# A change to a kernel

A Trainium2 kernel in Tile. Each change is traced through the code before it is run; then its result is given, and at the end why.

## The inputs

From the reference program:

~~~python
D_MODEL = 1024
BATCH = 1
SEQ = 256
DEPTH = 1
GRID_W = 64
CTX_LEN = 256
HEAD_DIM = 64
A_HEADS = 8
A_KV_HEADS = 2
A_GROUP = A_HEADS // A_KV_HEADS
A_WIDTH = A_HEADS * HEAD_DIM
B_HEADS = 4
B_V_DIM = 2 * HEAD_DIM
B_WIDTH = B_HEADS * B_V_DIM
N_BRANCH = 2
A_Q_COLS = A_HEADS * HEAD_DIM
A_KV_COLS = A_KV_HEADS * HEAD_DIM
B_QK_COLS = B_HEADS * 2 * HEAD_DIM
IN_SPLIT = [A_Q_COLS, A_KV_COLS, A_KV_COLS, B_QK_COLS, B_QK_COLS, B_WIDTH, D_MODEL, D_MODEL]
IN_COLS = sum(IN_SPLIT)
IN_OFFSETS = [int(v) for v in np.cumsum(IN_SPLIT)[:-1]]
ROPE_THETA = 10000.0
AXIS_PAIRS = HEAD_DIM // 4
Q_BLOCK = 128
N_EXPERTS = 32
TOP_K = 4
D_EXPERT = D_MODEL
SWIGLU_LIMIT = 7.0
SWIGLU_ALPHA = 1.702
MOE_BLOCK = 128
N_MOD = 6
EPS = 1e-6
SUBLN_EPS = 1e-5
N_HEADS_SB = 8
N_HEADS_FOX = 8
N_HEADS_MOBA = 8
BRANCH_WIDTH = 8 * HEAD_DIM
N_BRANCH_2 = 3
D_FF = 4 * D_MODEL
MOBA_BLOCK = 256
MOBA_TOPK = 3
MOBA_Q_CHUNK = 32
RMS_EPS = 1e-6
NEG_INF = -1e30
FORGET_BIAS_INIT = 2.0
def setup_inputs(seed=0):
    out = dict(first_inputs(seed))
    for name, value in second_inputs(seed + 1).items():
        if name != "x":
            out[name + "_2"] = value
    return out
def setup_inputs(seed=0):
    import zlib
    import numpy as np
    out = dict(_drawn_inputs(seed))
    spreads = {}
    factors = {'norm_attn': 4.557,
     'q_norm_a': 8.0,
     'k_norm_a': 8.0,
     'q_norm_b': 6.902,
     'k_norm_b': 7.443,
     'lambda_q1': 4.374,
     'lambda_q2': 181.104,
     'lambda_k2': 4.676,
     'subln_b': 3.871,
     'router_b': 3.994,
     'b_gate': 8.0,
     'b_up': 8.0,
     'b_down': 8.0,
     'norm_mix_2': 4.473,
     'norm_mlp_2': 9.299,
     'norm_final_2': 19.997}
    for name, (base, spread) in spreads.items():
        noise = np.random.default_rng([zlib.crc32(name.encode()), seed]).standard_normal(out[name].shape)
        drawn = base * np.exp(spread * noise) if base else spread * noise
        out[name] = __import__('jax').numpy.asarray(drawn.astype(out[name].dtype))
    for name, factor in factors.items():
        out[name] = (out[name] * factor).astype(out[name].dtype)
    return out
~~~

## The kernel

This version passes the check below. Parts that the changes do not touch are left out, as marked.

~~~python
from contextlib import ExitStack, nullcontext
import numpy as np
import concourse.bass as bass
import concourse.tile as tile
from concourse import mybir
F32 = mybir.dt.float32
F32R = mybir.dt.float32r
BF = mybir.dt.bfloat16
I32 = mybir.dt.int32
U32 = mybir.dt.uint32
AF = mybir.ActivationFunctionType
OP = mybir.AluOpType
AX = mybir.AxisListType
PSUM = bass.MemoryType.PSUM
D = 1024
T = 256
NE = 32
CAP = 64
NPAIR = NE // 2
# ... lines 20 to 26 stand in the diff
    ident = np.eye(128, dtype=np.float32)
    inv = (1.0 / (np.float32(10000.0) ** (np.arange(16, dtype=np.float32) / np.float32(16)))).astype(np.float32)
    tok = np.arange(T)
# ... lines 30 to 35 left out
    rope = np.concatenate([cos[:128], cos[128:], sin[:128], sin[128:]], axis=1)
# ... lines 37 to 42 left out
    moe = np.concatenate([iota, eid, base], axis=1)
    after = (p[:, None] > p[None, :]).astype(np.float32)
# ... lines 45 to 53 left out
    bf = mybir.dt.np(BF)
    return {
        "k_ident": ident,
        "k_rope": np.ascontiguousarray(rope, dtype=np.float32),
        "k_moe": np.ascontiguousarray(moe, dtype=np.float32),
# ... lines 59 to 65 left out
def build(tc, I, out):
    nc = tc.nc
    V, S, G, PE = nc.vector, nc.scalar, nc.gpsimd, nc.tensor
    es = ExitStack()
    def pool(name, bufs=1, st=None, **kw):
        return (st or es).enter_context(tc.tile_pool(name=name, bufs=bufs, **kw))
# ... lines 72 to 75 left out
    ring = pool("ring", bufs=SLOTS)
# ... lines 77 to 79 left out
    sl = {k: I[k][0] for k in (
# ... lines 81 to 83 left out
        src = [p for p, n in scratch[tag] for _ in range(n)]
# ... lines 85 to 95 left out
        def tile(self, shape, dt, name, tag):
            self.n += 1
            o = 1024 * (self.n % 2)
            return self.t[:shape[0], o:o + shape[1]]
    specs = []
    def feat(ap, c0, n):
        return ap[:, c0:c0 + n].rearrange("(j p) n -> p j n", p=128)
    def add(key, src, parts=1):
        def load(t):
            v = t[:, :].rearrange("p (k n) -> p k n", n=src.shape[2])
            n = src.shape[1] // parts
            for k in range(parts):
                nc.sync.dma_start(out=v[:, n * k:n * k + n], in_=src[:, n * k:n * k + n])
        specs.append((key, load))
    def add_cols(key, w, c0, ada=(0, 0)):
        src = feat(w, c0, 512)
# ... lines 112 to 116 left out
        src = w[r0:r0 + 512].rearrange("(k p) n -> p k n", p=128)
# ... lines 118 to 123 left out
        for _ in range(n):
# ... lines 125 to 162 left out
    add_cols(("wo", 0), sl["w_out"], 0)
    add_cols(("wo", 1), sl["w_out"], 512)
    def add_exp(nm, p):
        for jj in range(4):
            for ab in range(2):
                src = sl["w_" + nm][2 * p + ab][256 * jj:256 * jj + 256].rearrange("(p e) n -> p (e n)", e=2)
                def load(t, src=src):
                    nc.sync.dma_start(out=t[:, :], in_=src)
                specs.append(((nm, p, jj, ab), load))
    def add_last(h):
        for jh in range(2):
            for ab in range(2):
                src = sl["w_down"][2 * NPAIR - 2 + ab][512 * jh:512 * jh + 512, 512 * h:512 * h + 512]
# ... lines 176 to 180 left out
                specs.append((("down", NPAIR - 1, h, jh, ab), load))
# ... lines 182 to 188 left out
    for n, c0 in (("a", 0), ("b", 1536), ("c", 3080)):
        add_cols(("k2", n), sl["w_in_2"], c0 + 512)
        add_cols(("q2", n), sl["w_in_2"], c0)
        add_cols(("v2", n), sl["w_in_2"], c0 + 1024)
    for n in range(3):
        for h in range(2):
            add_cols(("g2", n, h), sl["w_in_2"], 4616 + 1024 * n + 512 * h)
        add_rows(("br", n), sl["w_branch_2"][n], 0)
    add_cols(("wo2", 0), sl["w_out_2"], 0)
    add_cols(("wo2", 1), sl["w_out_2"], 512)
    for c in range(9):
        if c < 8:
            add_cols(("fu", c), sl["w_up_2"], 512 * c)
        if c > 0:
            add_rows(("fd", c - 1), sl["w_down_2"], 512 * (c - 1))
    nxt = [0]
# ... lines 205 to 226 stand in the diff
        fill()
    def big(name):
        return ring.tile([128, 2048], F32, name=name, tag="w")
# ... lines 230 to 238 left out
    for c in range(9):
        if c < 8:
            dense_keys.append(("fu", c))
        if c > 0:
            dense_keys.append(("fd", c - 1))
    quarters = []
    half_order = [("qa", 0), ("qb", 0), ("kva", 0), ("qa", 1), ("kva", 1), ("qb", 1)]
    for key, hq in half_order + [(key, h) for key in ["kb"] + dense_keys[4:] for h in range(2)]:
        for q in (2 * hq, 2 * hq + 1):
            if key == "kva":
                quarters.append(((key, 0), q * 512, 512, q == 3))
            else:
                quarters.append(((key, q // 2), (q % 2) * 1024, 1024, q % 2 == 1))
# ... lines 252 to 256 left out
    def ensure_split(upto):
        while nsplit[0] < min(upto, limit[0]):
            i = nsplit[0]
            key, o, n, last = quarters[i]
            if key not in live:
                break
            t = live[key]
# ... lines 264 to 267 left out
            with tc.issue_after(split_after[1].ins) if split_after[1] else nullcontext():
                V.tensor_tensor(r32(wl[:, :n]), t[:, o:o + n], wh[:, :n], op=OP.subtract)
# ... lines 270 to 274 left out
    bg = []
    def pump(n=1):
        for _ in range(n):
# ... lines 278 to 288 left out
    def done_quarter():
        key = quarters[qi[0]][0]
        last = quarters[qi[0]][3]
# ... lines 292 to 299 left out
    def mm3_pair(ops, first=True, last=True):
# ... lines 301 to 303 left out
    def dense_tok(key, stats, ps, n, steps=1, qs=range(4), packed=False):
# ... lines 305 to 316 left out
    def dense_feat(key, hi, lo, ps, steps=1, qs=range(4)):
# ... lines 318 to 334 left out
        def tl(nm, dt=F32):
            return (early[0] if len(dims) > 2 else small).tile(dims, dt, name=nm, tag=f"{nm}{len(dims)}")
        m, i, y, t = tl("rs_m"), tl("rs_i", I32), tl("rs_y"), tl("rs_t")
        V.tensor_scalar(out=m, in0=ss, scalar1=scale, scalar2=eps, op0=OP.mult, op1=OP.add)
        V.tensor_scalar(out=i, in0=m.bitcast(I32), scalar1=1, scalar2=None, op0=OP.logical_shift_right)
        V.tensor_scalar(out=y.bitcast(I32), in0=i, scalar1=-1.0, scalar2=float(0x5F3759DF), op0=OP.mult, op1=OP.add)
        V.tensor_scalar(out=m, in0=m, scalar1=-0.5, scalar2=None, op0=OP.mult)
# ... lines 342 to 353 left out
        for _ in range(3):
# ... lines 355 to 366 left out
    kh = keep.tile([128, 512], BF, name="kh")
    identb, strict_b, ones_b = kh[:, 0:128], kh[:, 128:256], kh[:, 256:384]
    b3 = {nm: keep.tile([96, D], BF, name=nm + "3") for nm in ("b_gate", "b_up")}
# ... lines 370 to 372 left out
    def keep_warm(n, inst):
        t = bank("b", shape=(128, 256))
        with tc.issue_after(inst.ins):
            for _ in range(n):
                PE.matmul(t, ones_b, kh[:, 0:256], start=True, stop=True)
    def part_sq(parts, tt, h, src, junk=None):
        if junk is None:
            junk = scr([128, 1024], "junk", "wh")
        S.activation(r32(junk[:, :src.shape[1]]), src, AF.Square, accum_out=parts[:, tt, h:h + 1])
    def new_parts():
        return small.tile([128, 2, 2], F32, name="parts", tag="parts")
    def part_rstd(parts, out=None):
        ss = small.tile([128, 2], F32, name="ss", tag="ss")
        V.tensor_tensor(ss, parts[:, :, 0], parts[:, :, 1], op=OP.add)
        return rsqrt(ss, 2, 1.0 / D, 1e-6, out)
# ... lines 388 to 392 left out
    def feat_split(g, gcol, hi, lo):
        ps = bank("a", shape=(128, 2, T))
        transposed(ps, 2 * g, x_sb)
        for j in (2 * g, 2 * g + 1):
            aj = gcol[:, j:j + 1]
            last = S.activation(r32(hi[:, j]), ps[:, j % 2], AF.Copy, scale=aj)
            V.scalar_tensor_tensor(out=r32(lo[:, j]), in0=ps[:, j % 2], scalar=aj, in1=hi[:, j],
                                   op0=OP.mult, op1=OP.subtract)
        return last
    def row_sq(src):
        ss = small.tile([128, 2], F32, name="ss", tag="ss")
        for tt in range(2):
            junk = scr([128, 1024], "junk", "wh")
            last = S.activation(r32(junk), src[:, tt], AF.Square, accum_out=ss[:, tt:tt + 1])
        return ss, last
    last_v = [None]
    def feat_norm(xn, a, b, hi, lo, tmp_pool, groups, eng):
        for g in groups:
# ... lines 411 to 417 stand in the diff
                                            scalar2=b[:, j:j + 1], op0=OP.mult, op1=OP.add)
                eng.tensor_tensor(r32(lo[:, j]), tmp, hi[:, j], op=OP.subtract)
        return last
# ... lines 421 to 425 left out
    def split_out(hi, lo, src, scale=None):
        if scale is None:
            S.activation(r32(hi), src, AF.Copy)
            V.tensor_tensor(r32(lo), src, hi, op=OP.subtract)
        else:
            S.activation(r32(hi), src, AF.Copy, scale=scale)
            V.scalar_tensor_tensor(out=r32(lo), in0=src, scalar=scale, in1=hi, op0=OP.mult, op1=OP.subtract)
# ... lines 433 to 440 stand in the diff
        hi_t = p1.tile([128, 8, T], F32, name="hi_t")
        lo_t = p1.tile([128, 8, T], F32, name="lo_t")
        ga_b = p1.tile([128, D], F32, name="ga_b")
        rwa = p1.tile([128, 8, 32], F32, name="rwa")
        rw = p1.tile([128, 8, 32], F32, name="rw")
        rbr = p1.tile([1, 32], F32, name="rbr")
        xc = big3("xc", 2)
        rows = scr([96, 128], "rows", "wl")
        nc.sync.dma_start(out=x_sb, in_=sl["x"].rearrange("(t p) d -> p t d", p=128))
        nc.scalar.dma_start(out=ident, in_=I["k_ident"])
        for k, nm in enumerate(("c", "c_ctx", "norm_attn", "norm_mlp", "norm_mix_2", "norm_mlp_2", "b_ada")):
            src = I[nm]
# ... lines 453 to 457 left out
        for k, src in enumerate((I["b_ada"][:, 3072:4096], I["b_ada"][:, 4096:5120], I["norm_mlp"])):
            nc.scalar.dma_start(out=rows_p[4 * k:4 * k + 4], in_=src.rearrange("o (j p) -> (o j) p", p=256))
        set_room(5)
        nc.sync.dma_start(out=xc, in_=sl["ctx"].rearrange("(t p) d -> p t d", p=128))
# ... lines 462 to 464 left out
        set_room(8)
# ... lines 466 to 471 left out
        cols_p = p1.tile([128, 3, 2, 2, 2], F32, name="cols_p")
        V.tensor_copy(cols_p.rearrange("p k h b e -> p e (k h b)"), ps)
        ada_s = p1.tile([128, 8, 32], F32, name="ada_s")
        V.memset(ada_s, 0.0)
        sg = fnp.tile([128, 16], F32, name="sg", tag="sg")
        S.activation(sg, cols[:, 0:16], AF.Exp, scale=-1.0)
        V.tensor_scalar(out=sg, in0=sg, scalar1=1.0, scalar2=None, op0=OP.add)
        V.reciprocal(sg, sg)
        for r in range(2):
            V.tensor_tensor(ada_s[:, :, r], cols[:, 8 * r:8 * r + 8], sg[:, 8 * r:8 * r + 8], op=OP.mult)
        xn = big3("xn", 2)
        rx = rsqrt(row_sq(x_sb)[0], 2, 1.0 / D, 1e-6)
# ... lines 484 to 491 stand in the diff
                nc.gpsimd.dma_start(out=gains[:, k], in_=I[nm].to_broadcast([128, 64]))
        one_row = ones[:, 0:32]
        ada_queue = [(g, k) for g in (1, 2) for k in range(8)]
        mod0 = p1.tile([128, 2, 8, 2], F32, name="mod0")
        last_ab = [None]
        def ada_first(s):
            ps = bank("b", shape=(128, 256))
            for kk in range(4):
                w = live[("ada", 0, s, kk)].rearrange("p (k f n) -> p k f n", k=2, f=2)
# ... lines 501 to 508 left out
            mrow = p1.tile([128, 512], F32, name="mrow", tag="mrow")
            V.tensor_copy(mrow[:, 0:256], ps)
            pt = bank("b", shape=(128, 2, 128))
            for i in range(2):
                PE.transpose(pt[:, i], mrow[:, 128 * i:128 * i + 128], ident)
            v = pt.rearrange("p i (f q r) -> p f q i r", f=2, q=2)
# ... lines 515 to 520 left out
            for r in range(2):
                V.scalar_tensor_tensor(out=ab[:, 2 * r, js], in0=mod0[:, 1, js, r], scalar=1.0,
                                       in1=cols[:, 16 + 4 * s:20 + 4 * s], op0=OP.add, op1=OP.mult)
                last_ab[0] = V.tensor_copy(ab[:, 2 * r + 1, js], mod0[:, 0, js, r])
        def ada_one():
            g, j = ada_queue.pop(0)
            w = live[("ada", g, j)]
# ... lines 528 to 541 left out
            mrow = p1.tile([128, 512], F32, name="mrow", tag="mrow")
            V.tensor_copy(mrow, ps)
            pt = bank("b", shape=(128, 4, 128))
            for i in range(4):
                PE.transpose(pt[:, i], mrow[:, 128 * i:128 * i + 128], ident)
            bias = cols[:, 48 + 16 * g:64 + 16 * g].rearrange("p (c i) -> p i c", c=4)
            V.tensor_tensor(mod[:, g], pt.rearrange("p i (c r) -> p i c r", r=32)[:, :, :, 0:2],
# ... lines 549 to 554 left out
            for h in range(2):
                V.tensor_tensor(abp[:, 2 - g, h], v[:, h], cols_p[:, g - 1, h], op=OP.add)
            if g == 2:
# ... lines 558 to 564 stand in the diff
                add_row(mrow, 2, mrow, 1)
                late["rows"] = mrow
        ada_step.append(ada_one)
        def add_row(dst, c0, mrow, k):
            brow = pp.tile([128, 512], F32, name="brow", tag="pexp1")
# ... lines 570 to 575 left out
        def bcast_rows(dst, c0, mrow):
            mh = pp.tile([128, 512], F32, name="mh", tag="pexp1" if c0 else "pexp")
            rows_ = slice(32 * c0, 32 * c0 + 33)
            S.activation(r32(mh[rows_]), mrow[rows_], AF.Copy)
            ml = pp.tile([128, 512], F32, name="ml", tag="pexp1" if c0 else "pexp")
            V.tensor_tensor(r32(ml[rows_]), mrow[rows_], mh[rows_], op=OP.subtract)
            def spread():
                for h in range(2):
# ... lines 584 to 587 left out
                    S.copy(dst[:, 512 * h:512 * h + 512], ps)
            return spread
        ab = p1.tile([128, 4, 8], F32, name="ab")
        ada_first(0)
        chi = big3("chi", 8)
# ... lines 593 to 599 stand in the diff
            s = slice(128 * tt, 128 * tt + 128)
            return (lambda j: hi[:, j, s], lambda j: lo[:, j, s])
        tiles4 = [stat(hi_t, lo_t, 0), stat(hi_t, lo_t, 1), stat(chi, clo, 0), stat(chi, clo, 1)]
# ... lines 603 to 608 left out
        kb_t = (big3("kb_t", 4), big3("kb_l", 4))
        qq = [big(nm).rearrange("p (w i t) -> p w i t", w=2, i=4) for nm in ("qq", "ql")]
        qa_t, qb_t = [tuple(q[:, k] for q in qq) for k in range(2)]
# ... lines 612 to 626 stand in the diff
            for e in range(2):
                V.tensor_tensor(t4[:, :nh, :, e], s4[:, :, :, 1 - e],
                                g4[:, :, e].unsqueeze(1).to_broadcast([128, nh, 32]), op=OP.mult)
            V.tensor_tensor(t1, s3, cg[:, k, tt].unsqueeze(1).to_broadcast([128, nh, 64]), op=OP.mult)
            if vw is not None:
                V.tensor_tensor(pd, vw(t1), vw(t2), op=OP.add)
            else:
                V.tensor_tensor(dst, dst, t2[:, :nh], op=OP.add)
        def key_post(ps, nh, gk, dst_t):
            n = 64 * nh
            ss = fnp.tile([128, 4, 8], F32, name="kss", tag="kss")
# ... lines 638 to 641 left out
            def t_rs():
                state["r"] = rsqrt(ss[:, :, :nh], (4, nh), 1.0 / 64, 1e-6)
            def t_rot(tt):
# ... lines 645 to 651 stand in the diff
                    V.tensor_tensor(kr[:, :nh], ps[tt][:, :n].rearrange("p (h d) -> p h d", d=64),
                                    gains[:, gk].unsqueeze(1).to_broadcast([128, nh, 64]), op=OP.mult)
                V.tensor_tensor(kr[:, :nh], kr[:, :nh],
                                state["r"][:, tt].unsqueeze(2).to_broadcast([128, nh, 64]), op=OP.mult)
                state[tt] = kr
            def t_tr(tt):
                kr = state.pop(tt)
                pt = bank("b", shape=(128, 4, 128))
                for i in range(nh // 2):
                    PE.transpose(pt[:, i], kr[:, 2 * i:2 * i + 2].rearrange("p h d -> p (h d)"), ident)
                if nh == 2:
                    split_out(*(d[:, 128 * tt:128 * tt + 128] for d in dst_t), pt[:, 0])
                else:
                    split_out(*(d[:, :, 128 * tt:128 * tt + 128] for d in dst_t), pt)
# ... lines 666 to 670 left out
            tasks.append(seq(lambda: t_ss(0), lambda: t_ss(1)))
            tasks.append(seq(lambda: t_ss(2), lambda: t_ss(3), t_rs))
            tasks.append(lambda: t_rot(0))
            tasks.append(lambda: t_rot(1))
            tasks.append(seq(lambda: t_tr(0), lambda: t_rot(2)))
            tasks.append(seq(lambda: t_tr(1), lambda: t_rot(3)))
            tasks.append(lambda: t_tr(2))
            tasks.append(lambda: t_tr(3))
            return tasks
        def query_post(ps, gk, dst_t, rs, permute):
            ss = fnp.tile([128, 2, 8], F32, name="qss", tag="qss")
# ... lines 682 to 688 stand in the diff
                else:
                    rope_apply(ps[tt], 8, gk, tt, qr)
                state[tt] = qr
# ... lines 692 to 694 left out
            def t_tr(tt):
                qr = state.pop(tt)
                pt = bank("b", shape=(128, 4, 128))
                for i in range(4):
                    PE.transpose(pt[:, i], qr[:, 2 * i:2 * i + 2].rearrange("p h d -> p (h d)"), ident)
                split_out(*(d[:, :, 128 * tt:128 * tt + 128] for d in dst_t), pt)
# ... lines 701 to 709 left out
        def softmax_exp(ps, scale, tag):
            mx = fnp.tile([128, 4], F32, name="mx", tag="mx")
            V.reduce_max(out=mx[:, 0:1], in_=ps, axis=AX.X)
            V.tensor_scalar(out=mx[:, 1:2], in0=mx[:, 0:1], scalar1=scale, scalar2=-1.0, op0=OP.mult, op1=OP.mult)
            pe_ = pp.tile([128, 512], F32, name="pexp", tag=tag)
# ... lines 715 to 717 left out
        def attend_a():
            units = [(i, a, qt) for i in range(4) for qt in range(2) for a in range(2)]
            zs = {}
            probs = {}
            pts = {}
            def score_pair(u):
                i, _, qt = units[u]
                ops = []
                for a in range(2):
                    r = slice(64 * a, 64 * a + 64)
                    zs[u + a] = bank("b")
                    ops.append((zs[u + a], *(q[r, i, 128 * qt:128 * qt + 128] for q in qa_t), ka_t[0][r], ka_t[1][r]))
                mm3_pair(ops)
            def soft(u):
                i, a, qt = units[u]
                pr, rl = softmax_exp(zs.pop(u), rsqa[:, qt, 4 * a + i:4 * a + i + 1], "pexp")
                G.tensor_scalar(out=pr, in0=pr, scalar1=rl, scalar2=1.0, op0=OP.mult, op1=OP.mult)
                probs[u] = pr
            def trans(u):
# ... lines 737 to 743 stand in the diff
                o = pts[i, qt][:, :, a]
                if u % 2:
                    V.tensor_copy(o, pt)
                else:
                    S.copy(o, pt)
            def pv(i, qt):
                pt = pts.pop((i, qt))
                ps = bank("b", shape=(128, 128))
                for kc in range(4):
                    for a in range(2):
                        PE.matmul(ps[64 * a:64 * a + 64], va[:, kc, 64 * a:64 * a + 64], pt[:, kc, a],
                                  start=kc == 0, stop=kc == 3)
                s = slice(128 * qt, 128 * qt + 128)
# ... lines 757 to 769 left out
        def attend_b():
            units = [(h, qt) for h in range(4) for qt in range(2)]
            st = {}
            zs = {}
            def score_pair(u):
                h, qt = units[u]
                ops = []
                for m in range(2):
                    r = slice(64 * m, 64 * m + 64)
                    zs[m] = bank("b")
                    ops.append((zs[m], *(q[r, h, 128 * qt:128 * qt + 128] for q in qb_t), kb_t[0][r, h], kb_t[1][r, h]))
                mm3_pair(ops)
            def soft(u, m):
                h, qt = units[u]
                pr, rl = softmax_exp(zs.pop(m), rsqb[:, qt, 2 * h + m:2 * h + m + 1], "pexp" if m == 0 else "pexp1")
                if m == 0:
                    st[u] = (pr, rl)
                else:
                    p0, r0 = st[u]
                    G.tensor_scalar(out=pr, in0=pr, scalar1=rl, scalar2=nlam, op0=OP.mult, op1=OP.mult)
                    V.scalar_tensor_tensor(out=p0, in0=p0, scalar=r0, in1=pr, op0=OP.mult, op1=OP.add)
                    st[u] = p0
            def trans(u):
                h, qt = units[u]
                pr = st.pop(u)
# ... lines 795 to 801 stand in the diff
                h, qt = units[u]
                at_ = st.pop(u)
                ps = bank("b", shape=(128, 128))
                for kc in range(4):
                    PE.matmul(ps, at_[:, kc], vb[:, kc, 128 * h:128 * h + 128], start=kc == 0, stop=kc == 3)
                if "sb" not in late:
                    late["sb"] = va_sb[:, 1024:].rearrange("p (t h d) -> p t h d", t=2, h=4)
                S.copy(late["sb"][:, qt, h], ps)
# ... lines 810 to 820 left out
                return run
            def fin1():
                yb_sb = late["sb"]
# ... lines 824 to 830 stand in the diff
                for qt in range(2):
                    y = yb_sb[:, qt]
                    V.tensor_tensor(y, y, r[:, qt].unsqueeze(2).to_broadcast([128, 4, 128]), op=OP.mult)
                    V.tensor_tensor(y, y, subln.unsqueeze(1).to_broadcast([128, 4, 128]), op=OP.mult)
            def fin2(qt):
                def run():
                    pt = bank("b", shape=(128, 4, 128))
                    for h in range(4):
                        PE.transpose(pt[:, h], late["sb"][:, qt, h], ident)
                    s = slice(128 * qt, 128 * qt + 128)
                    split_out(late["yb"][:, 0, :, s], late["yb"][:, 1, :, s], pt)
# ... lines 842 to 844 left out
        with tc.issue_after(split_last[0].ins):
            ss, last = row_sq(xc)
        with tc.issue_after(last.ins):
            ensure_split(3)
        rc = rsqrt(ss, 2, 1.0 / D, 1e-6)
        for tt in range(2):
            G.tensor_scalar(out=xc[:, tt], in0=xc[:, tt], scalar1=rc[:, tt:tt + 1], scalar2=1.0,
                            op0=OP.mult, op1=OP.mult)
        psq = [bank("a") for _ in range(2)]
# ... lines 854 to 862 stand in the diff
                V.tensor_tensor(cg[:, k], rope[:, 0:2], gk, op=OP.mult)
                gs = gains[:, k].rearrange("p (i e) -> p i e", e=2)
                for tt in range(2):
                    so = sgn[:, k, tt].rearrange("p (i e) -> p i e", e=2)
                    si = rope[:, 2 + tt].rearrange("p (i e) -> p i e", e=2)
# ... lines 868 to 870 left out
        pk = [bank("a") for _ in range(2)]
        ps = [pk[ti // 2][:, 256 * (ti % 2):256 * (ti % 2) + 256] for ti in range(4)]
        split_after[0] = last_c
        dense_tok("kva", tiles4, ps, 256, qs=(0, 1), packed=True)
        split_after[0] = None
        ada_first(1)
# ... lines 877 to 893 stand in the diff
            S.copy(va[:, 2 * b:2 * b + 2], v[:, :, 128:256])
        f = key_post([kr0[:, tt] for tt in range(4)], 2, 1, ka_t)
        for g in f[:4]:
# ... lines 897 to 899 left out
        bg.extend(f[4:])
# ... lines 901 to 903 left out
        bg.extend(f[2:])
        ps = [bank("a") for _ in range(4)]
# ... lines 906 to 910 left out
        bg.extend(f[4:])
        bg.extend(attend_a())
        ps = [bank("a") for _ in range(4)]
        dense_tok("vb", tiles4, ps, 512, steps=2)
        for tt in range(4):
            (S.copy if tt % 2 else V.tensor_copy)(vb[:, tt], ps[tt])
# ... lines 917 to 923 stand in the diff
        lam = p1.tile([128, 4], F32, name="lam")
        lj = fnp.tile([128, 64], F32, name="lj", tag="lj")
        for k in range(2):
            V.scalar_tensor_tensor(out=lj, in0=lams[:, 2 * k], scalar=1.0, in1=lams[:, 2 * k + 1],
                                   op0=OP.mult, op1=OP.mult, accum_out=lam[:, k:k + 1])
        S.activation(lam[:, 0:2], lam[:, 0:2], AF.Exp)
        V.tensor_tensor(lam[:, 2:3], lam[:, 1:2], lam[:, 0:1], op=OP.subtract)
        V.tensor_scalar(out=lam[:, 3:4], in0=lam[:, 2:3], scalar1=-0.2, scalar2=None, op0=OP.add)
        nlam = lam[:, 3:4]
        with tc.issue_after(split_last[0].ins):
            nc.scalar.dma_start(out=kc, in_=I["k_moe"])
# ... lines 935 to 942 stand in the diff
            for b in range(2):
                S.activation(tg[c // 2][:, (c % 2) * 4 + 2 * b:(c % 2) * 4 + 2 * b + 2], ps[b], AF.Tanh, scale=0.5)
        flush()
        while ada_queue:
            ada_one()
# ... lines 948 to 970 stand in the diff
            key = ("oab", h)
            for q in range(4):
                wh, wl = next_quarter(key)
# ... lines 974 to 989 left out
            for b in range(2):
                j = 4 * h + 2 * b
                m1 = pp.tile([128, 2, T], F32, name="m1", tag="pexp")
                m2 = pp.tile([128, 2, T], F32, name="m2", tag="pexp1")
# ... lines 994 to 996 left out
                split_out(hi_t[:, j:j + 2], lo_t[:, j:j + 2], m1, 0.5)
        V.scalar_tensor_tensor(out=v42(abm[:, 0]), in0=mod_vec(4, 0), scalar=1.0, in1=v42(cols[:, 24:32]),
                               op0=OP.add, op1=OP.mult)
# ... lines 1000 to 1002 left out
        V.tensor_copy(shb, abm[:, 1].unsqueeze(2).to_broadcast([128, 8, 128]))
        ps_b = bank("b", shape=(128, 32))
# ... lines 1005 to 1011 stand in the diff
                    V.tensor_copy(rbb, ps_b)
            return run
        parts = new_parts()
        pl = bank("b", shape=(128, 2, 32))
        routed = [None]
        def router(h):
            xt = scr([128, 4, T], "xt", "wh")
            def t(b):
                def run():
# ... lines 1021 to 1025 left out
                    (V.tensor_copy if b else S.copy)(xt[:, 2 * b:2 * b + 2], ps)
                return run
            def m():
                for k in range(4):
                    j = 4 * h + k
                    for tt in range(2):
                        routed[0] = PE.matmul(pl[:, tt], xt[:, k, 128 * tt:128 * tt + 128], rwa[:, j],
                                              start=j == 0 and tt == 0, stop=j == 7 and tt == 1)
# ... lines 1034 to 1040 stand in the diff
                m1 = pp.tile([128, 512], F32, name="m1", tag="pexp")
                V.tensor_tensor(m1, ps[tt], ga_b[:, s], op=OP.mult)
                V.tensor_tensor(x_sb[:, tt, s], x_sb[:, tt, s], m1, op=OP.add)
                part_sq(parts, tt, h, x_sb[:, tt, s])
            bg.extend(router(h))
        flush()
# ... lines 1047 to 1060 stand in the diff
        for tt in range(2):
            V.scalar_tensor_tensor(out=lg[:, tt], in0=pl[:, tt], scalar=rr[:, tt:tt + 1], in1=rbb,
                                   op0=OP.mult, op1=OP.add)
# ... lines 1064 to 1072 left out
        V.tensor_tensor(pr, mx[:, :, 0:4], mx[:, :, 0:1].to_broadcast([128, 2, 4]), op=OP.subtract)
# ... lines 1074 to 1079 left out
        sel_b = m1.tile([128, 2, 32], BF, name="sel_b")
        with nc.allow_low_precision(reason="at most one of the four is 1, the others are 0"):
            V.tensor_reduce(out=sel_b, in_=eq.rearrange("p t k e -> p t e k"), axis=AX.X, op=OP.add)
        acc = [[bank("b") for _ in range(2)] for _ in range(2)]
        with tc.issue_after(routed.ins):
            for tt in range(2):
                for h in range(2):
                    routed = PE.matmul(acc[tt][h], kh[0:32, 384:512], kh[0:32], start=True, stop=False)
        keep_warm(8, routed)
# ... lines 1089 to 1093 left out
        V.scalar_tensor_tensor(out=pos, in0=pp_, scalar=1.0, in1=sel_b, op0=OP.add, op1=OP.mult)
        V.tensor_scalar(out=pos, in0=pos, scalar1=-1.0, scalar2=None, op0=OP.add)
        def token_weights():
# ... lines 1097 to 1103 left out
            V.tensor_tensor(t, wt, w3[:, :, 0], op=OP.subtract)
# ... lines 1105 to 1178 left out
        def down_bias():
            bd = m2.tile([32, D], F32, name="bd", tag="xg")
            nc.scalar.dma_start(out=bd, in_=sl["b_down"])
            pt = bank("a", shape=(32, T))
# ... lines 1183 to 1236 left out
        def trans(p):
            a = state.pop(("g", p))
            at_ = state["at", p] = m1.tile([128, 8, 128], F32, name="at", tag="at")
# ... lines 1240 to 1250 left out
        def at_of(p):
            at_ = state["at", p]
# ... lines 1253 to 1285 left out
        def overflow():
            nv = nc.values_load(nov[0:1, 0:1], min_val=0, max_val=16)
            with tc.If(nv > 0):
                with tc.For_i(0, nv, 1):
# ... lines 1290 to 1345 left out
                    for h in range(2):
                        ps = block_mm("gate", lambda j: xo[:, j], h)
                        bt = block_bias("b_gate", h)
# ... lines 1349 to 1355 left out
                        bt = block_bias("b_up", h)
# ... lines 1357 to 1396 left out
        scratch["wh"].append((Halves(big("tail")), 2))
        parts = new_parts()
        ps_k = last = None
# ... lines 1400 to 1403 left out
        for h in range(2):
            down_last(h, (lambda: features(0)) if h else None)
            last = mid_last[0]
            scatter(NPAIR - 1, (h,))
            if h:
                ps_k = [bank("a", shape=(128, 2, T)) for _ in range(2)]
                with tc.issue_after(last.ins):
# ... lines 1411 to 1417 left out
            if h:
                features(1)
                last = mid_last[0]
# ... lines 1421 to 1430 stand in the diff
        kvp = pool("kvp", bufs=2, st=ph)
        q1 = pool("q1", st=ph)
        q2 = pool("q2", bufs=2, st=ph)
        q3 = pool("q3", bufs=3, st=ph)
        after = q1.tile([128, 128], F32, name="after")
        after_f = q1.tile([128, 128], F32, name="after_f")
        with tc.issue_after(begun.ins):
            nc.scalar.dma_start(out=after_f, in_=I["k_after"])
            km = q1.tile([128, 2816], BF, name="km")
# ... lines 1440 to 1444 left out
            nc.scalar.dma_start(out=fw, in_=feat(sl["w_in_2"], 3072, 8))
# ... lines 1446 to 1449 left out
        G.tensor_copy(r32(after), after_f)
        r2 = q1.tile([128, 2], F32, name="r2")
        part_rstd(parts, r2)
        rbc = q1.tile([128, T], F32, name="rbc")
        def spread():
# ... lines 1455 to 1459 left out
            S.copy(rbc, ps)
        bg.extend([lambda: None, lambda: None, spread])
        rbc2 = rbc.unsqueeze(1).to_broadcast([128, 2, T])
        tiles2 = [(lambda j, s=slice(128 * tt, 128 * tt + 128): hi_t[:, j, s],
                   lambda j, s=slice(128 * tt, 128 * tt + 128): lo_t[:, j, s]) for tt in range(2)]
        kqv = {}
        fh, fl = (q1.tile([128, 8, 8], F32, name=x) for x in ("fh", "fl"))
        def project(n):
# ... lines 1468 to 1470 left out
            qt = q2.tile([128, 4, T], F32, name="qt", tag="qt")
            if n == "a":
                ps = ps_k
                dense_feat(("k2", n), hi_t, lo_t, ps, qs=(2, 3))
# ... lines 1475 to 1502 left out
        def pv_pair(n, i, w0, w1):
            kt, qt, vt = kqv[n]
# ... lines 1505 to 1514 left out
        def stick():
            n = "a"
            raw, zs, sps, ws = {}, {}, {}, {}
            kt, qt, vt = kqv[n]
# ... lines 1519 to 1595 left out
        def soft(n):
            kt, qt, vt = kqv[n]
            raw, ps_, pts = {}, {}, {}
# ... lines 1599 to 1626 left out
            def s1(h):
                p = ps_.pop(h)
                pt = bank("b", shape=(128, 384))
# ... lines 1630 to 1706 left out
        parts = new_parts()
# ... lines 1708 to 1719 left out
        V.tensor_tensor(rq, r, r, op=OP.mult)
# ... lines 1721 to 1735 left out
        def finish(tt):
# ... lines 1737 to 1743 left out
            st = small.tile([128, 1], F32, name="st", tag="st")
# ... lines 1745 to 1796 left out
~~~

## The check

Each version is built for the chip and then run in the instruction-level simulator with its race detector on. The run must end, and the outputs must be finite and agree with the reference within bounds. A version can fail by a data race, a semaphore race, a deadlock, NaN or inf, wrong values, a read of memory that it has not written, or a refusal by the build. The simulator fills memory that was never written with NaN and refuses most reads of bytes that still belong to an earlier tile. Tile gives a tile its slot at its first write; tiles of one tag take their slots in the order in which the code first writes them, while other ready work may be reordered; a deadlock over slots is found when the kernel is built.

## Change 1, to the kernel above

~~~diff
--- before.py
+++ after.py
@@ -20,7 +20,7 @@
 SLOTS = 12
 EXPERT = ("gate", "up", "down")
 AHEAD = 5
-EXTRA = 7
+EXTRA = (3, 4)
 OVER_AT = 6
 def host_constants():
     p = np.arange(128)
@@ -205,22 +205,33 @@
     live = {}
     room = [0]
     extra = []
-    in_extra = set()
+    experts = [False]
     def fill():
-        while len(live) < room[0] and nxt[0] < len(specs):
+        while nxt[0] < len(specs):
             key, load = specs[nxt[0]]
-            if extra and key[0] not in EXPERT and sum(k[0] not in EXPERT for k in live) >= AHEAD:
+            if experts[0] and key[0] not in EXPERT and sum(k[0] not in EXPERT for k in live) >= AHEAD:
                 break
+            src = None
+            if key[0] in EXPERT or not experts[0]:
+                for pl, n, held in extra:
+                    if len(held) < n:
+                        src = pl
+                        held.add(key)
+                        break
+            if src is None:
+                if len(live) - sum(len(h) for _, _, h in extra) >= room[0]:
+                    break
+                src = ring
             nxt[0] += 1
-            src = ring
-            if extra and len(in_extra) < EXTRA and key[0] in EXPERT:
-                src = extra[0]
-                in_extra.add(key)
             live[key] = src.tile([128, 2048], F32, name="w", tag="w")
             load(live[key])
     def free(key):
         live.pop(key)
-        in_extra.discard(key)
+        for _, _, held in extra:
+            held.discard(key)
+        fill()
+    def more_room(st, name, n, **kw):
+        extra.append((pool(name, bufs=n, st=st, reuse_waits="tile", **kw), n, set()))
         fill()
     def set_room(n):
         room[0] = n
@@ -411,7 +422,7 @@
             ps = bank("a", shape=(128, 2, T))
             transposed(ps, 2 * g, xn)
             for j in (2 * g, 2 * g + 1):
-                tmp = tmp_pool.tile([128, T], F32, name="fn_t", tag="fn_t")
+                tmp = tmp_pool.tile([128, T], F32, name="fn_t", tag=("pexp", "pexp1")[j % 2])
                 last = S.activation(r32(hi[:, j]), ps[:, j % 2], AF.Identity, bias=b[:, j:j + 1],
                                     scale=a[:, j:j + 1])
                 last_v[0] = V.tensor_scalar(out=tmp, in0=ps[:, j % 2], scalar1=a[:, j:j + 1],
@@ -433,8 +444,12 @@
     def body():
         S.preload_act_table_set("exp_and_others")
         ph = ExitStack()
+        begin = ExitStack()
         p1 = pool("p1", st=ph)
         more_scratch(ph)
+        att = ExitStack()
+        pa = pool("pa", bufs=2, st=att, side="right")
+        pa1 = pool("pa1", st=att, side="right")
         pp = pool("pp", bufs=2, st=ph)
         fnp = pool("fnp", bufs=4, st=ph)
         early.append(fnp)
@@ -484,8 +499,8 @@
         for tt in range(2):
             scaled = G.tensor_scalar(out=xn[:, tt], in0=x_sb[:, tt], scalar1=rx[:, tt:tt + 1], scalar2=1.0,
                                      op0=OP.mult, op1=OP.mult)
-        rope = p1.tile([128, 4, 64], F32, name="rope")
-        gains = p1.tile([128, 4, 64], F32, name="gains")
+        rope = pa1.tile([128, 4, 64], F32, name="rope")
+        gains = pa1.tile([128, 4, 64], F32, name="gains")
         with tc.issue_after(scaled.ins):
             nc.gpsimd.dma_start(out=rope, in_=I["k_rope"].rearrange("p (a b) -> p a b", a=4))
             for k, nm in enumerate(("q_norm_a", "k_norm_a", "q_norm_b", "k_norm_b")):
@@ -558,7 +573,8 @@
                 V.scalar_tensor_tensor(out=abp[:, 0], in0=abp[:, 0], scalar=1.0, in1=cols_p[:, 2], op0=OP.add,
                                        op1=OP.mult)
             if g == 1:
-                grow = cg.rearrange("p k t d -> p (k t d)")
+                grow = p1.tile([128, 512], F32, name="grow")
+                G.memset(grow[0:33], 0.0)
                 add_row(grow, 0, mrow, 0)
                 late["row"] = grow
             if g == 2:
@@ -593,7 +609,7 @@
         clo = big3("clo", 8)
         set_room(8)
         ensure_split(1)
-        last = feat_norm(xn, ab[:, 0], ab[:, 1], hi_t, lo_t, fnp, (0, 1), V)
+        last = feat_norm(xn, ab[:, 0], ab[:, 1], hi_t, lo_t, pp, (0, 1), V)
         with tc.issue_after(last.ins):
             ensure_split(2)
         def stat(hi, lo, tt):
@@ -612,15 +628,15 @@
         rsqa = p1.tile([128, 2, 8], F32, name="rsqa")
         rsqb = p1.tile([128, 2, 8], F32, name="rsqb")
         def sumsq(src, nh, ss):
-            sq = pp.tile([128, 512], F32, name="sq", tag="sq")
+            sq = pa.tile([128, 512], F32, name="sq", tag="sq")
             S.activation(sq[:, :64 * nh], src, AF.Square)
             V.tensor_reduce(out=ss, in_=sq[:, :64 * nh].rearrange("p (h d) -> p h d", d=64), axis=AX.X, op=OP.add)
         def rope_apply(src, nh, k, tt, dst, vw=None, pd=None):
             s3 = src.rearrange("p (h d) -> p h d", d=64)
             t1 = dst
             if vw is not None:
-                t1 = pp.tile([128, 8, 64], F32, name="t1", tag="sq")
-            t2 = pp.tile([128, 8, 64], F32, name="t2", tag="sq")
+                t1 = pa.tile([128, 8, 64], F32, name="t1", tag="sq")
+            t2 = pa.tile([128, 8, 64], F32, name="t2", tag="sq")
             s4 = src.rearrange("p (h i e) -> p h i e", i=32, e=2)
             t4 = t2.rearrange("p h (i e) -> p h i e", e=2)
             g4 = sgn[:, k, tt].rearrange("p (i e) -> p i e", e=2)
@@ -645,7 +661,7 @@
                 if nh == 2:
                     kr = ps[tt].rearrange("p (h d) -> p h d", d=64)
                 else:
-                    kr = pp.tile([128, 8, 64], F32, name="kr", tag="kr")
+                    kr = pa.tile([128, 8, 64], F32, name="kr", tag="kr")
                 if tt < 2:
                     rope_apply(ps[tt][:, :n], nh, gk, tt, kr[:, :nh])
                 else:
@@ -682,7 +698,7 @@
             state = {}
             def t_rot(tt):
                 sumsq(ps[tt], 8, ss[:, tt])
-                qr = pp.tile([128, 8, 64], F32, name="kr", tag="kr")
+                qr = pa.tile([128, 8, 64], F32, name="kr", tag="kr")
                 if permute:
                     pr = qr.rearrange("p (i a) d -> p a i d", a=2)
                     rope_apply(ps[tt], 8, gk, tt, qr, lambda t: t.rearrange("p (a i) d -> p a i d", a=2), pr)
@@ -737,7 +753,7 @@
                 i, a, qt = units[u]
                 pr = probs.pop(u)
                 if (i, qt) not in pts:
-                    pts[i, qt] = pp.tile([128, 4, 2, 128], F32, name="pt", tag="pt")
+                    pts[i, qt] = pa.tile([128, 4, 2, 128], F32, name="pt", tag="pt")
                 pt = bank("b", shape=(128, 4, 128))
                 for kc in range(4):
                     PE.transpose(pt[:, kc], pr[:, 128 * kc:128 * kc + 128], ident)
@@ -795,7 +811,7 @@
                 pt = bank("b", shape=(128, 4, 128))
                 for kc in range(4):
                     PE.transpose(pt[:, kc], pr[:, 128 * kc:128 * kc + 128], ident)
-                at_ = pp.tile([128, 4, 128], F32, name="at", tag="pt")
+                at_ = pa.tile([128, 4, 128], F32, name="at", tag="pt")
                 (S.copy if u % 2 else V.tensor_copy)(at_, pt)
                 st[u] = at_
             def pv(u):
@@ -824,7 +840,7 @@
                 late["yb"] = big("yb").rearrange("p (w i t) -> p w i t", w=2, i=4)
                 ss = fnp.tile([128, 2, 4], F32, name="bss", tag="bss")
                 for qt in range(2):
-                    sq = pp.tile([128, 512], F32, name="sq", tag="sq")
+                    sq = pa.tile([128, 512], F32, name="sq", tag="sq")
                     S.activation(sq, yb_sb[:, qt].rearrange("p h d -> p (h d)"), AF.Square)
                     V.tensor_reduce(out=ss[:, qt], in_=sq.rearrange("p (h d) -> p h d", d=128), axis=AX.X, op=OP.add)
                 r = rsqrt(ss, (2, 4), 1.0 / 128, 1e-5)
@@ -854,9 +870,9 @@
         dense_tok("qa", tiles2, psq, 512, qs=(0, 1))
         psb = [bank("a") for _ in range(2)]
         dense_tok("qb", tiles2, psb, 512, qs=(0,))
-        last_c = feat_norm(xc, ab[:, 2], ab[:, 3], chi, clo, fnp, (0, 1), G)
-        cg = p1.tile([128, 4, 2, 64], F32, name="cg")
-        sgn = p1.tile([128, 4, 2, 64], F32, name="sgn")
+        last_c = feat_norm(xc, ab[:, 2], ab[:, 3], chi, clo, pp, (0, 1), G)
+        cg = pa1.tile([128, 4, 2, 64], F32, name="cg")
+        sgn = pa1.tile([128, 4, 2, 64], F32, name="sgn")
         with tc.issue_after(last_v[0].ins):
             for k in range(4):
                 gk = gains[:, k].unsqueeze(1).to_broadcast([128, 2, 64])
@@ -877,17 +893,17 @@
         limit[0] = n1
         split_after[:] = [last_c, last_ab[0]]
         ensure_split(7)
-        feat_norm(xn, ab[:, 0], ab[:, 1], hi_t, lo_t, fnp, (2, 3), V)
+        feat_norm(xn, ab[:, 0], ab[:, 1], hi_t, lo_t, pp, (2, 3), V)
         dense_tok("qa", tiles2, psq, 512, qs=(2, 3))
         split_after[:] = [None, None]
-        feat_norm(xc, ab[:, 2], ab[:, 3], chi, clo, fnp, (2, 3), G)
+        feat_norm(xc, ab[:, 2], ab[:, 3], chi, clo, pp, (2, 3), G)
         f = query_post(psq, 0, qa_t, rsqa, True)
         f[0]()
         f[1]()
         bg.extend(f[2:])
         dense_tok("kva", tiles4, ps, 256, qs=(2, 3), packed=True)
         flush()
-        kr0 = p1.tile([128, 4, 128], F32, name="kr0")
+        kr0 = pa1.tile([128, 4, 128], F32, name="kr0")
         for b in range(2):
             v = pk[b].rearrange("p (t n) -> p t n", t=2)
             S.copy(kr0[:, 2 * b:2 * b + 2], v[:, :, 0:128])
@@ -917,7 +933,7 @@
         subln = p1.tile([128, 128], F32, name="subln")
         with tc.issue_after(split_last[0].ins):
             nc.scalar.dma_start(out=subln, in_=I["subln_b"].to_broadcast([128, 128]))
-        lams = pp.tile([128, 4, 64], F32, name="lams", tag="sq")
+        lams = pa.tile([128, 4, 64], F32, name="lams", tag="sq")
         for k, nm in enumerate(("lambda_q1", "lambda_k1", "lambda_q2", "lambda_k2")):
             nc.scalar.dma_start(out=lams[:, k], in_=I[nm].to_broadcast([128, 64]))
         V.tensor_scalar(out=subln, in0=subln, scalar1=0.8, scalar2=None, op0=OP.mult)
@@ -935,8 +951,26 @@
             nc.scalar.dma_start(out=kh, in_=I["k_half"])
             nc.scalar.dma_start(out=rw, in_=sl["router_w"].rearrange("(j p) n -> p j n", p=128))
             nc.scalar.dma_start(out=rbr, in_=I["router_b"])
+        def bias_parts(nm):
+            o = b3[nm]
+            t = pa.tile([96, D], F32, name="bt", tag="pt")
+            for k in range(3):
+                nc.scalar.dma_start(out=t[32 * k:32 * k + 32], in_=sl[nm])
+            def first():
+                S.copy(o, t)
+                V.tensor_tensor(t, t, o, op=OP.subtract)
+            def second():
+                u = pa.tile([96, D], BF, name="bu", tag="kr")
+                S.copy(o[32:64], t[32:64])
+                S.copy(u[64:96], t[64:96])
+                V.tensor_tensor(t[64:96], t[64:96], u[64:96], op=OP.subtract)
+            def third():
+                S.copy(o[64:96], t[64:96])
+            return [first, second, third]
+        bias_tasks = bias_parts("b_gate") + bias_parts("b_up")
         tg = [big3(f"tg{k}", 8) for k in range(2)]
         bg.extend(attend_b())
+        bg.extend(bias_tasks)
         for c in range(4):
             ps = [bank("a", shape=(128, 2, T)) for _ in range(2)]
             dense_feat(("g1", c), hi_t, lo_t, ps, steps=3)
@@ -948,23 +982,8 @@
         spreads = bcast_rows(ga_b, 0, late["row"]), bcast_rows(gm_b, 2, late["rows"])
         yb_hi, yb_lo = late["yb"][:, 0], late["yb"][:, 1]
         set_room(7)
-        def bias_parts(nm):
-            o = b3[nm]
-            t = pp.tile([96, D], F32, name="bt", tag="pt")
-            for k in range(3):
-                nc.scalar.dma_start(out=t[32 * k:32 * k + 32], in_=sl[nm])
-            def first():
-                S.copy(o, t)
-                V.tensor_tensor(t, t, o, op=OP.subtract)
-            def second():
-                u = pp.tile([96, D], BF, name="bu", tag="kr")
-                S.copy(o[32:64], t[32:64])
-                S.copy(u[64:96], t[64:96])
-                V.tensor_tensor(t[64:96], t[64:96], u[64:96], op=OP.subtract)
-            def third():
-                S.copy(o[64:96], t[64:96])
-            return [first, second, third]
-        bias_tasks = bias_parts("b_gate") + bias_parts("b_up")
+        att.close()
+        more_room(begin, "first", EXTRA[0], side="right")
         for h in range(2):
             pso = [bank("a", shape=(128, 2, T)) for _ in range(2)]
             psq = [bank("b", shape=(128, 2, T)) for _ in range(2)]
@@ -1005,7 +1024,6 @@
         PE.matmul(ps_b, ones[0:1, :], rbr, start=True, stop=False)
         def router_bias(k):
             def run():
-                bias_tasks[k]()
                 for j in (2 * k, 2 * k + 1):
                     PE.matmul(ps_b, shb[:, j], rw[:, j], start=False, stop=j == 7)
                 if k == 3:
@@ -1034,7 +1052,8 @@
             return [t(0), t(1), m]
         for h in range(2):
             ps = [bank("a") for _ in range(2)]
-            bg.extend(bias_tasks[4:] if h else [router_bias(k) for k in range(4)])
+            if h == 0:
+                bg.extend(router_bias(k) for k in range(4))
             dense_tok(("wo", h), tiles2, ps, 512, steps=1 + h)
             for tt in range(2):
                 s = slice(512 * h, 512 * h + 512)
@@ -1047,14 +1066,15 @@
         set_room(12)
         less_scratch()
         ph.close()
-        begun = moe(pl, parts, routed[0])
+        begun = moe(pl, parts, routed[0], begin)
         block2(*begun)
-    def moe(pl, parts, routed):
+    def moe(pl, parts, routed, begin):
         ph = ExitStack()
         m1 = pool("m1", st=ph)
         m2 = pool("m2", bufs=2, st=ph)
-        extra.append(pool("more", bufs=EXTRA, st=ph, reuse_waits="tile"))
-        set_room(SLOTS + EXTRA)
+        experts[0] = True
+        set_room(SLOTS)
+        more_room(ph, "more", EXTRA[1])
         rr = m1.tile([128, 2], F32, name="rr")
         part_rstd(parts, rr)
         lg = m1.tile([128, 2, 32], F32, name="lg")
@@ -1421,10 +1441,12 @@
             for tt in range(2):
                 part_sq(parts, tt, h, x_sb[:, tt, 512 * h:512 * h + 512], m1.tile([128, 512], F32, name="sq", tag="e2"))
         ph.close()
+        begin.close()
         return hi, lo, parts, ps_k, last
     def block2(hi_t, lo_t, parts, ps_k, begun):
         ph = ExitStack()
         extra.clear()
+        experts[0] = False
         set_room(5)
         less_scratch()
         more_scratch(ph)
~~~

### Trace

1. Hunks in order.
- `EXTRA = (3, 4)`; `fill`/`free` now keep a list `extra` of `(pool, n, held)`, a flag `experts`, and a new `more_room`.
- `feat_norm`: `tmp` moves from tag `fn_t` in `fnp` to `pexp`/`pexp1` in `pp`.
- `body`: `begin`, `att`, and right-side pools `pa` (bufs 2) and `pa1`.
- `rope`, `gains`, `cg`, `sgn`, `kr0` go to `pa1`. Tags `sq`, `kr`, `pt` go to `pa`.
- `grow` becomes its own `p1` tile with a memset of rows 0 to 32.
- `bias_parts` moves before `attend_b`; its tasks join `bg` after it and leave `router_bias`.
- `att.close()`, then pool `first` (3 slots) on the right; `moe` gets `begin`, `room` 12 and pool `more` (4 slots). `begin.close()` ends `moe`; `block2` clears `experts`.

2. Space. Per partition, `pa` holds two slots each of `sq` (2048), `kr` (2048) and `pt` (4096): 16384 bytes. `pa1` holds `rope` 1024, `gains` 1024, `cg` 2048, `sgn` 2048, `kr0` 2048: 8192. The sum is 24576, exactly the 3 × 8192 of `first`. `grow` adds 2048, while removal of `fn_t` (4 × 1024) takes 4096 away. `tmp` is 1024 in tags that already hold `[128, 512]` F32. In `moe`, 3 + 4 tiles equal the old 7. Growth is nowhere positive, provided that the right side is a stack of its own.

3. Loader before `moe`. With `extra` empty, `len(live) - 0 >= room[0]` stops where `len(live) < room[0]` stopped. After `set_room(7)` and `more_room(begin, "first", 3)`, three keys enter `held`, and the ring takes a new key only while fewer than 7 live keys are in it, so the ring's budget for `big` tiles is unchanged. At `set_room(12)` the ring takes 12. Does a key leave `held`? `free` discards it from each set, then fills. That frees one of exactly `bufs` slots.

4. Loader inside `moe`. `experts[0] = True`, `set_room(SLOTS)` gives 12 ring + 3 `first`, and `more` adds 4: 19, the old `SLOTS + EXTRA`. Non-expert keys skip `extra` by `key[0] in EXPERT or not experts[0]` and are capped at `AHEAD`. Could a block-2 key sit in `first` when `begin.close()` runs? Before `moe` at most 15 keys are live; the specs after `wo` are expert weights, with 8 keys for each weight of a pair over 16 pairs, so no block-2 key is reached while `experts[0]` is False. By the end of `moe` all expert keys are consumed. For `big("tail")` the ring holds what it held before: experts prefer the seven extra slots and at most 5 others are live. `extra.clear()` precedes the next `set_room(5)`, so no load goes to a closed pool.

5. Does anything read a `pa` or `pa1` tile after `att.close()`? The old `grow` was a view of `cg`, and `late["row"]` is read by `bcast_rows(ga_b, 0, late["row"])` and by `spread` later. The new `grow` lives in `p1`, closed only by `ph.close()`. `attend_b` tasks (`sq`, `at_`) and the bias tasks are in `bg`; `flush()` precedes `att.close()`. `ada_one` leftovers run before it too. The printed loops after it use `pp`, `p1` and the ring.

6. `grow` contents. `bcast_rows` with `c0 = 0` reads `mrow[0:33]`. Previously all of `cg` was written. Now `G.memset(grow[0:33], 0.0)` covers rows 0 to 32 and all 512 columns, and `add_row` then writes its rows. The body of `add_row` is left out, but it had the same destination rows. The memset is SBUF on GpSimd from partition 0, legal. Write-after-write is ordered by the tracked dependency. No NaN remains in the read range.

7. `feat_norm` tags. For `j` = 0, 1, 2, 3 the tags alternate, two buffers each, so four temporaries are available, as before. Each is written by `V.tensor_scalar`, read once by `eng.tensor_tensor` and released. `hi` is read by both versions alike. The `pexp1` users `brow` and `ml` are likewise short-lived. With `eng` = G the reuse wait crosses engines and is generated. No tile here waits on a later one of its own tag.

8. The `pt` tag. `bias_parts("b_gate")` and `("b_up")` write two `bt` tiles by DMA before `attend_b` runs, and `pa` has two `pt` slots. Both are then held until `third` of each, whose code comes after all `attend_b` tasks, while `trans(0)` wants `at_` with tag `pt`. Is that a cycle? `at_` waits for the `bt` of `b_gate` to be released. That release needs `S.copy(o, t)`, the subtract, `u`, and the last copies. Their inputs: `t` from DMA, `o` in `keep`, and `u` on tag `kr`.

9. Follow `u`. The `kr` tag's earlier users are key and query tiles, whose tasks were queued before `attend_a` in the printed code; their readers are PE transposes through bank `b` tiles older than those of `attend_b`. Nothing in that chain needs an `at_`. `u` for `b_gate` and `u` for `b_up` take the two `kr` slots, released by their own subtract. No bias task uses PSUM or sits in an `issue_after` block. So bias work is ready as soon as the DMAs land, and ready work may be placed ahead of the blocked `at_` copy. If some `attend_a` tasks remain unrun, the order is old `pts`, `bt`, `bt`, new `pts`: the old ones are released by `pv`, which needs no new `pts`; the same argument then holds. The graph has no cycle, though it relies on reordering.

10. Bias values. `first` must precede `second` and `third`; `bg.extend(bias_tasks)` keeps them so. The three DMAs cover rows 0 to 95; `u[64:96]` is written before it is read. In the subtracts both SBUF inputs start at 0, or both at 64: same quadrant. `b3` is next read in `moe`, after the flush. `router_bias(k)` no longer indexes `bias_tasks`; the generator in `bg.extend` is consumed at once and keeps its `k`.

11. Handover of the right side. `first` overlies `pa`/`pa1` bytes; loads into it must wait for the last attention readers. Those accessors were all traced before `att.close()`, so the pool releases cover them. `begin` closes after `moe`'s `ph`, and the right stack holds only `first` then. The sides used by `more_scratch` are left out.

12. Weighing. No fault followed to a failure. The riskiest new access is the `bt`/`at_` sharing of two `pt` slots, closed by the bias tasks depending only on the DMA, `keep` and older `kr` tiles. Next is the weight load over the closed attention pools, closed by `flush()` before `att.close()`. Forecast: the version should pass, with a slot deadlock at build as the leftover risk.

Verdict before the run: it passes the check (chance of passing: 77 in 100).

### Result

The version passed the check. It also gave the right result on a Trainium2 chip.

## Why change 1 passed

A near version read memory that it had not written, or went out of bounds:

~~~text
RuntimeError: Attempt to read data for sbuf tensor grow_1711 (id: 263) accessed memory that's partially uninitialized
~~~

From that version to this one:

~~~diff
--- before.py
+++ after.py
@@ -575,4 +575,5 @@
             if g == 1:
                 grow = p1.tile([128, 512], F32, name="grow")
+                G.memset(grow[0:33], 0.0)
                 add_row(grow, 0, mrow, 0)
                 late["row"] = grow
~~~

The easiest place to break was `grow`. It used to be a view of `cg`, all of whose columns the loop `V.tensor_tensor(cg[:, k], rope[:, 0:2], gk, op=OP.mult)` had filled, so every row held numbers before `add_row` touched it. The change gives `grow` its own `p1` tile that nothing has written.

`bcast_rows(ga_b, 0, late["row"])` takes `rows_ = slice(32 * c0, 32 * c0 + 33)`, that is rows 0 to 32. It reads them in `S.activation(r32(mh[rows_]), mrow[rows_], AF.Copy)` and again in the subtract. `add_row` evidently fills only some of those rows; its body is left out.

`G.memset(grow[0:33], 0.0)` writes exactly the 33 rows read, over all 512 columns, before `add_row`. The near version lacks only this line. Its run stopped with "sbuf tensor grow_1711 ... partially uninitialized": some of the bytes read had been written and some had not. The message names no reader; likely it is that activation.

The rule, that memory must be written before it is read, comes from the check and the message. In the passing kernel before the change, the full write of `cg` gave the protection. What the near version would do on a chip was not run.

The trace in hindsight. The forecast was right. Step 6 decided it: it matched the read `mrow[0:33]` to the memset's rows 0 to 32 and noted that all of `cg` had been written earlier. No step that carries the forecast is false; step 5 adds that `spread` reads `late["row"]`, which no printed line shows: the printed reads of `mrow` are the ones that make `mh` and `ml`. The recounts hold: 16384 + 8192 = 24576 = 3 × 8192, and 12 + 3 + 4 = 19. The build and run settle the doubt of steps 8 and 9 over `bt` and `at_` on two `pt` slots: no slot deadlock. They also bear out the handover of the closed pools. Step 12 ranked that slot sharing as the riskiest access, while the near run shows `grow` was the exposed one. Step 4 (spec order), step 6 (the rows `add_row` writes) and step 11 (sides of `more_scratch`) rested on left-out lines.

To carry over. When a tile that was a view of a fully written buffer becomes a fresh allocation, compare the rows its readers span with the rows its writers fill, and look for a write that covers the gap before the first read.
